# A change to a kernel

A Trainium2 kernel in raw Bass. Each change is traced through the code before it is run; then its result is given, and at the end why.

## The inputs

From the reference program:

~~~python
D_MODEL = 1024
BATCH = 1
SEQ = 512
DEPTH = 1
CTX_LEN = 256
GRID_W = 64
HEAD_DIM = 128
N_Q_HEADS = D_MODEL // HEAD_DIM
N_KV_HEADS = N_Q_HEADS // 4
GQA_GROUP = N_Q_HEADS // N_KV_HEADS
ROPE_AXIS_DIM = HEAD_DIM // 2
ROPE_THETA = 10000.0
Q_BLOCK = 128
CONV_DIM = D_MODEL
CONV_WIDTH = 31
PEER_HEADS = 8
PEER_N_KEYS = 128
PEER_EXPERTS = PEER_N_KEYS * PEER_N_KEYS
PEER_TOPK = 16
PEER_KEY_DIM = 256
PEER_HALF = PEER_KEY_DIM // 2
PEER_CHUNK = 128
N_MOD = 6
EPS = 1e-6
Q_W = N_Q_HEADS * HEAD_DIM
KV_W = N_KV_HEADS * HEAD_DIM
IN_SPLITS = (Q_W, Q_W + KV_W, Q_W + 2 * KV_W, Q_W + 2 * KV_W + 2 * CONV_DIM, Q_W + 2 * KV_W + 2 * CONV_DIM + D_MODEL)
IN_W = IN_SPLITS[-1] + D_MODEL
N_MIXERS = 4
HEAD_DIM_2 = 64
N_Q_HEADS_2 = D_MODEL // HEAD_DIM_2
N_KV_HEADS_2 = 4
GQA_GROUP_2 = N_Q_HEADS_2 // N_KV_HEADS_2
ATTN_Q_DIM = N_Q_HEADS_2 * HEAD_DIM_2
ATTN_KV_DIM = N_KV_HEADS_2 * HEAD_DIM_2
ATTN_IN_DIM = ATTN_Q_DIM + 2 * ATTN_KV_DIM
SWA_WINDOW = 128
def setup_inputs(seed=0):
    out = dict(first_inputs(seed))
    for name, value in second_inputs(seed + 1).items():
        if name != "x":
            out[name + "_2"] = value
    return out
def setup_inputs(seed=0):
    import zlib
    import numpy as np
    out = dict(_drawn_inputs(seed))
    spreads = {}
    factors = {'ctx': 4.949,
     'b_mod': 3.969,
     'norm1_g': 2.966,
     'q_norm_g': 8.0,
     'k_norm_g': 8.0,
     'conv_b': 8.0,
     'conv_ln_g': 3.062,
     'conv_ln_b': 8.0,
     'norm_mix_2': 5.83,
     'norm_ffn_2': 4.054,
     'swa_sinks_2': 30.808}
    for name, (base, spread) in spreads.items():
        noise = np.random.default_rng([zlib.crc32(name.encode()), seed]).standard_normal(out[name].shape)
        drawn = base * np.exp(spread * noise) if base else spread * noise
        out[name] = __import__('jax').numpy.asarray(drawn.astype(out[name].dtype))
    for name, factor in factors.items():
        out[name] = (out[name] * factor).astype(out[name].dtype)
    return out
~~~

## The kernel

This version passes the check below. Parts that the changes do not touch are left out, as marked.

~~~python
from contextlib import ExitStack
import concourse.bass as bass
from concourse import mybir
F32 = mybir.dt.float32
F32R = mybir.dt.float32r
BF16 = mybir.dt.bfloat16
U32 = mybir.dt.uint32
ACT = mybir.ActivationFunctionType
ALU = mybir.AluOpType
AX = mybir.AxisListType
P = 128
D = 1024
KT = D // P
T = 512
TT = T // P
CTX = 256
S1 = T + CTX
ST = S1 // P
NH, NKV = 8, 2
TAPS = 31
PAD = TAPS // 2
GW = T + 2 * PAD
HP = 16
PH = HP // 2
TOPK = 16
# ... lines 26 to 29 left out
EPS = 1e-6
MOD_N = 6 * KT
RAW_SLOTS = 4
MOD1 = 2 * KT
MOD2A = 3 * KT
MOD_RING = RAW_SLOTS
U = MOD1
KV = U + 2 * KT
Q = KV + 4
# ... lines 39 to 47 left out
GU = SO + KT
DN = GU + 2 * FT
PANELS = DN + FT
TOPS_AT = (13, 21, 30, 39, 49, 59, 71, 83)
RAW = RAW_SLOTS
# ... lines 53 to 58 stand in the diff
                  ("conv_b", KT), ("ln_g", KT), ("ln_b", KT), ("q_g", 1), ("k_g", 1), ("mix", KT), ("ffn", KT),
                  ("final2", KT), ("c", 2 * KT), ("sinks", NH2), ("slopes", NH2), ("ident", P), ("ones", P),
                  ("perm", P), ("iota", P), ("zero", 1)):
    SMALL[_name] = (_at, _n)
    _at += _n
SMALL_N = _at
ARENA = 20736
A_G = 0
A_CONV = A_G + KT * GW
A_K = A_CONV + KT * T
# ... lines 69 to 76 left out
A_QN = A_SIN + T
A_ROT = A_QN + 2 * T
A_VF = A_ROT + 2 * T
A_P = A_X
# ... lines 81 to 83 left out
A_FOLD = A_MOD2 + RAW_SLOTS * D
# ... lines 85 to 92 left out
A_TK = A_IJ + 64 * TOPK
# ... lines 94 to 107 left out
def build(nc, panels, mod2_d, small, xT_d, ctxT_d, rope_d, keys_d, dist_d, w_d, ge_d, out):
    with ExitStack() as ctx:
# ... lines 110 to 117 left out
        a_hi = sb("a_hi", [P, KT, T], F32R)
        a_lo = sb("a_lo", [P, KT, T], F32R)
        b_hi = sb("b_hi", [P, KT, T], F32R)
        b_lo = sb("b_lo", [P, KT, T], F32R)
        sm = sb("sm", [P, SMALL_N])
        mod = sb("mod", [P, MOD_N, 2])
        gs1 = sb("gs1", [P, KT])
        gs1c = sb("gs1c", [P, KT])
        gs2 = sb("gs2", [P, KT])
        c_act = sb("c_act", [P, KT, 2])
        token = sb("token", [P, TT + 1])
        tiny = sb("tiny", [P, 64])
        sq = sb("sq", [P, 2, T])
        rstd = sb("rstd", [P, T])
        nt = sb("nt", [P, 2, T])
        ar = sb("ar", [P, ARENA])
        ps = ctx.enter_context(nc.psum_tensor("ps", [P, 8, T], F32))
# ... lines 135 to 144 left out
        def col(name, i=0, n=1):
            at = SMALL[name][0] + i
            return sm[:, at:at + n]
        ident, ones, perm = col("ident", 0, P), col("ones", 0, P), col("perm", 0, P)
        f32 = lambda ap: ap.bitcast(F32)
        def sems(names):
            return [sem(n) for n in names.split()]
# ... lines 152 to 154 left out
        used = sem("used")
        bank_done = sem("bank_done")
        bank_free = sem("bank_free")
        small_in, x_in, ctx_in, rope_in, keys_in, dist_in, out_written = sems(
# ... lines 159 to 161 left out
        c_ready, folds, folds2, summed2, mod_done = sems("c_ready folds folds2 summed2 mod_done")
        sq_ready, sq_used, rt_ready, rstd_ready, nt_ready, nhi_ready, h_ready = sems(
            "sq_ready sq_used rt_ready rstd_ready nt_ready nhi_ready h_ready")
        x_ready = sem("x_ready")
        gate_ready, pair_done, co_mul = sems("gate_ready pair_done co_mul")
# ... lines 167 to 175 stand in the diff
        qk_ready, s_ready, s_done, soft_d, soft_e, picks, pick_ready = sems(
            "qk_ready s_ready s_done soft_d soft_e picks pick_ready")
        zeros_ready, zero_out = sems("zeros_ready zero_out")
        scattered = [sem(f"scattered{t}") for t in range(TT)]
        ge_out = [sem(f"ge_out{i}") for i in range(4)]
        wg_in = [sem(f"wg_in{i}") for i in range(4)]
        z_ready, zhi_ready, zlo_ready, y_done, y1_ready = sems("z_ready zhi_ready zlo_ready y_done y1_ready")
        v2_feat, v2_turned, v2_done = sems("v2_feat v2_turned v2_done")
        sc2, bias2, mx2, nmx2, e2, snk2, den2, rec2, pn2, pt2, ptc2, pv2, ohi2, o2 = sems(
            "sc2 bias2 mx2 nmx2 e2 snk2 den2 rec2 pn2 pt2 ptc2 pv2 ohi2 o2")
        act_done, dhi_ready, dlo_ready, y2_done, out_done = sems("act_done dhi_ready dlo_ready y2_done out_done")
        g_pad = area(A_G, KT, GW)
        conv = area(A_CONV, KT, T)
        kT = area(A_K, NKV, S1)
# ... lines 190 to 196 stand in the diff
        fold1 = nt[:, :, :].rearrange("p a b -> p (a b)").rearrange("p (s c n) -> p s c n", s=4, c=2)
        mod2_ring = area(A_MOD2, RAW, D)
        fold2 = area(A_FOLD, 8, P)
        gate_c = area(A_GATE, KT, T)
        cos, sin = area(A_COS, T), area(A_SIN, T)
        q_n = area(A_QN, 2, T)
        q_rot = area(A_ROT, 2, T)
        prob = area(A_P, TT, S1)
# ... lines 205 to 223 left out
        def r_of(g):
            return g - U if g < EV else g - U - NK
# ... lines 226 to 228 left out
        def _(sp):
# ... lines 230 to 240 left out
            def load_mod(h):
                at = slice(MOD_RING + h * RAW, MOD_RING + (h + 1) * RAW)
# ... lines 243 to 261 left out
            sp.wait_ge(zeros_ready, 1)
            for n in range(ZEROS):
                rows_ = slice(n * NK // ZEROS, (n + 1) * NK // ZEROS)
                sp.dma_start(w_d[rows_].rearrange("i j t -> j i t"),
                             rstd[:, :].unsqueeze(1).to_broadcast([P, NK // ZEROS, T])).then_inc(zero_out, 16)
            with sp.Fori((AO + RAW - KV) // 4, (GC + RAW - KV) // 4) as i:
                for u in range(4):
                    load_dyn(i, KV, u)
            def load_mod2(n, slot):
                sp.dma_start(mod2_ring[:, slot, :], mod2_d[bass.ds(n, 1)].rearrange("a p n -> (a p) n")).then_inc(mod2_in[slot], 16)
            sp.wait_ge(o_ready, NH + 2)
# ... lines 273 to 279 stand in the diff
            for n in range(2 * KT):
                load_dyn(0, GC + RAW + n, 0)
                if n in behind:
                    next_mod2(behind[n])
            for u in range(4):
                load_dyn(0, WO + RAW, u)
# ... lines 286 to 289 left out
            sp.wait_ge(h_ready, 3 * KT)
            sp.dma_start(keys, keys_d).then_inc(keys_in, 16)
# ... lines 292 to 323 left out
        def _(pe):
            def panel(g, u, bank, hi, lo, free, ready=None):
                pe.wait_ge(lo_ready, g + (1 - U))
                pe.wait_ge(bank_free, free)
                for k in range(KT):
                    if ready:
                        pe.wait_ge(ready[0], ready[1] + k + 1)
                    w_h = whi[:, u % SPLIT, k * P:(k + 1) * P]
                    w_l = wlo[:, u % SPLIT, k * P:(k + 1) * P]
                    pe.matmul(bank, w_h, hi[:, k, :], start=(k == 0), stop=False)
                    pe.matmul(bank, w_h, lo[:, k, :], start=False, stop=False)
                    last = pe.matmul(bank, w_l, hi[:, k, :], start=False, stop=(k == KT - 1))
                last.then_inc(used, 1)
            def strips(first, count, hi, lo, after=None, ready=None):
                def four(i, ready=None):
                    for u in range(4):
                        panel(i * 4 + (first + u), u, ps[:, u, :], hi, lo, i * 4 + (r_of(first) + u + 1), ready if u == 0 else None)
                        if after:
                            after(i, u)
                    if after:
                        after(i, 4)
                four(0, ready)
                if count > 4:
                    with pe.Fori(1, count // 4) as i:
                        four(i)
# ... lines 349 to 359 left out
                return after
            def mod_panel(n, src):
                for k in range(KT):
                    last = pe.matmul(ps[:, 7, 2 * n:2 * n + 2], src[:, k * P:(k + 1) * P], c_act[:, k, :],
                                     start=(k == 0), stop=(k == KT - 1))
# ... lines 365 to 371 stand in the diff
            pe.wait_ge(c_ready, 1)
            for n in range(MOD_RING):
                pe.wait_ge(landed[n], 16)
                mod_panel(n, raw[:, n, :])
            mod_sums(0)
            norm_stats(0)
            pe.wait_ge(mod_in[2], 16)
            for n in range(MOD_RING + 2 * RAW, MOD1):
# ... lines 380 to 390 left out
            def head_stats(n, slot, width=T):
                pe.wait_ge(ksq, n + 1)
                if not isinstance(n, int) or n:
                    pe.wait_ge(krt, n)
                pe.matmul(ps[:, 4, 0:width], ones, sq[:, slot, 0:width], start=True, stop=True).then_inc(kstat, 1)
            def head_rot(m, slot, normed):
                pe.wait_ge(kn, normed)
                if not isinstance(m, int) or m:
                    pe.wait_ge(ksin, m)
                pe.matmul(ps[:, 5, :], perm, q_n[:, slot, :], start=True, stop=True).then_inc(krot, 1)
            def kv_panel(u):
                g = KV + u
                pe.wait_ge(lo_ready, g + (1 - U))
                pe.wait_ge(bank_free, r_of(g) + 1)
                for k in range(KT):
                    split3(ps[:, u, :], u, k, a_hi[:, k, :], a_lo[:, k, :], k == 0, k == KT - 1)
                for k in range(KT):
                    if u == 0:
# ... lines 409 to 414 stand in the diff
                    pe.wait_ge(v_feat_ready, 4)
                else:
                    pe.wait_ge(v_done, 1)
                for s in range(ST):
                    last = pe.transpose(ps[:, 6 + s // 3, (s % 3) * P:(s % 3 + 1) * P],
                                        v_feat[:, u, s * P:(s + 1) * P], ident)
                last.then_inc(v_turned, 1)
            kv_panel(0)
            kv_panel(1)
            head_stats(0, 0)
            kv_panel(2)
            head_rot(0, 0, 1)
            head_stats(1, 1, CTX)
            kv_panel(3)
            head_stats(2, 0)
            def q_after(i, u):
# ... lines 431 to 468 stand in the diff
                for j in range(ST):
# ... lines 470 to 486 stand in the diff
                    hi, lo = (a_hi, a_lo) if u % 2 == 0 else (b_hi, b_lo)
                    panel(i * 4 + (AO + u), u, ps[:, u, :], hi, lo, i * 4 + (r_of(AO) + u + 1))
            def gate_panel(k):
                panel(GC + k, k % 4, ps[:, k % 4, :], a_hi, a_lo, r_of(GC) + k + 1)
            gate_panel(0)
            pe.wait_ge(tap_done, 5 * TAPS)
            pe.wait_ge(tap5_done, TAPS)
            pe.wait_ge(tap6_done, TAPS)
            pe.wait_ge(pool_tap, TAPS)
            for k in range(KT):
                last = pe.matmul(ps[:, 4, :], ones, conv[:, k, :], start=(k == 0), stop=(k == KT - 1))
            last.then_inc(cv_sum, 1)
            gate_panel(1)
            gate_panel(2)
            for k in range(KT):
                pe.wait_ge(cv_sq, k + 1)
                pe.matmul(ps[:, 5, :], ones, sq[:, k % 2, :], start=(k == 0), stop=(k == KT - 1)).then_inc(cv_used, 1)
# ... lines 504 to 510 stand in the diff
                panel(CO + k, k % 4, ps[:, k % 4, :], b_hi, b_lo, r_of(CO) + k + 1, (cv_ready, 0) if k == 0 else None)
                for pair in ((k,) if k < 4 else (2 * k - 4, 2 * k - 3)):
                    mod2_sums(pair, 6)
            strips(WO, KT, a_hi, a_lo, stats_after(2), (m_ready, 0))
            norm_stat(2, KT - 1)
            for pair in range(MOD2A // 2, (MOD_N - MOD1) // 2):
                mod2_sums(pair, 6)
            def key_scores(i, u):
                for v in ((u - 1,) if 0 < u < 4 else (3,) if u == 4 else ()):
# ... lines 520 to 526 left out
                    for t in range(TT):
                        last = pe.matmul(ps[:, 4 + v, t * P:(t + 1) * P], q_key[:, v % 2, t * P:(t + 1) * P],
# ... lines 529 to 559 left out
            for u in range(2):
                pe.wait_ge(v2_feat, u + 1)
                for s in range(TT):
                    last = pe.transpose(ps[:, 4 + u, s * P:(s + 1) * P], v2_feat_sb[:, u, s * P:(s + 1) * P], ident)
# ... lines 564 to 568 left out
            def swa_scores(n):
# ... lines 570 to 573 left out
                for r in range(4):
                    dst = ps[:, 2 * (n % 2) + r // 2, (r % 2) * 256 + (P if b == 0 else 0):(r % 2) * 256 + 256]
                    last = pe.matmul(dst, q2[rows_, kt * 4 + r, b * P:(b + 1) * P],
                                     k2[rows_, kt, max(b - 1, 0) * P:(b + 1) * P], start=True, stop=True)
                last.then_inc(sc2, 1)
            def swa_turn(n):
# ... lines 580 to 584 left out
                for s in tiles:
                    for r in range(4):
                        last = pe.transpose(ps[:, 4 + s, r * P:(r + 1) * P], s2[:, n % 3, r * 256 + s * P:r * 256 + (s + 1) * P], ident)
                last.then_inc(pt2, 1)
            def swa_values(n):
# ... lines 590 to 596 left out
                for s in tiles:
                    last = pe.matmul(ps[rows_, 6 + n % 2, :], v2[:, b - 1 + s, kv * HD2:(kv + 1) * HD2], p2T[:, s, :],
# ... lines 599 to 623 left out
        def _(act):
# ... lines 625 to 630 left out
            def step(i, first, u):
                hi_next(i, first, u)
                act.wait_ge(used, i * 4 + (first + u + 1))
# ... lines 634 to 644 left out
            def norm_hi(n, dst, shift, width=T):
                for k in range(KT):
                    act.wait_ge(nt_ready, n * KT + k + 1)
                    act.activation(dst[:, k, 0:width], nt[:, k % 2, 0:width], ACT.Identity, bias=shift(k)).then_inc(nhi_ready, 1)
            act.wait_ge(small_in, 16)
            c_in = col("c", 0, 2 * KT).rearrange("p (a b) -> p a b", b=2)
            act.activation(c_act[:, :, :], c_in, ACT.Silu).then_inc(c_ready, 1)
# ... lines 652 to 654 left out
            norm_sq(1, x_ctx, CTX, rstd_c)
            hi(U, 0)
            norm_hi(0, a_hi, lambda k: mod[:, k, 0:1])
            def gates(first, count, bank_of):
                with act.Fori(0, count // 4) as i:
                    for u in range(4):
# ... lines 661 to 668 stand in the diff
                act.wait_ge(kstat, n + 1)
                if not isinstance(n, int) or n:
                    act.wait_ge(kn, n)
                act.activation(rstd[:, 0:width], ps[:, 4, 0:width], ACT.Sqrt, bias=EPS, scale=1.0 / P).then_inc(krt, 1)
            hi_next(0, KV, 0)
            hi_next(0, KV, 1)
            act.wait_ge(pair_done, KT)
            act.wait_ge(used, KV + 1)
            head_sq(0, 0, ps[:, 0, :])
            hi_next(0, KV, 2)
            act.wait_ge(used, KV + 2)
            head_sq(1, 1, ps[:, 6, 0:CTX], CTX)
            head_rt(0)
            head_sq(2, 0, ps[:, 1, :])
            hi_next(0, KV, 3)
            head_rt(1, CTX)
# ... lines 685 to 731 stand in the diff
                if panel_:
                    hi_next(k // 4, GC, k % 4)
                if gate:
                    act.wait_ge(used, GC + k + 1)
                    act.wait_ge(cv_sum, 1)
                    act.activation(gate_c[:, k, :], ps[:, k % 4, :], ACT.Sigmoid).then_inc(bank_free, 1)
            def conv_act(k):
# ... lines 739 to 741 left out
                act.activation(sq[:, k % 2, :], nt[:, k % 2, :], ACT.Silu, bias=col("ln_b", k), scale=col("ln_g", k)).then_inc(cv_act, 1)
# ... lines 743 to 847 left out
            def swa_exp(n):
                o = 16 * (n % 3)
                act.wait_ge(nmx2, 2 * (n + 1))
                for r in range(4):
                    act.activation(s2[:, n % 3, r * 256:(r + 1) * 256], s2[:, n % 3, r * 256:(r + 1) * 256], ACT.Exp,
                                   bias=tiny[:, o + 4 + r:o + 5 + r], accum_out=tiny[:, o + 8 + r:o + 9 + r]).then_inc(e2, 1)
# ... lines 854 to 901 left out
        def _(dve):
# ... lines 903 to 909 left out
            def step(i, first, u):
                lo_next(i, first, u)
                dve.wait_ge(used, i * 4 + (first + u + 1))
# ... lines 913 to 916 left out
            def norm_apply(m, src, gain, shift, hi_, lo_, width=T, r=rstd[:, :]):
                def low(k):
                    dve.wait_ge(nhi_ready, m * KT + k + 1)
                    dve.scalar_tensor_tensor(lo_[:, k, 0:width], nt[:, k % 2, 0:width], shift(k), f32(hi_[:, k, 0:width]),
                                             ALU.add, ALU.subtract).then_inc(h_ready, 1)
                for k in range(KT):
                    if k >= 2:
                        low(k - 2)
                        dve.wait_ge(h_ready, m * KT + k - 1)
                    elif m:
                        dve.wait_ge(h_ready, m * KT)
                    dve.scalar_tensor_tensor(nt[:, k % 2, 0:width], src[:, k, 0:width], gain(k), r,
                                             ALU.mult, ALU.mult).then_inc(nt_ready, 1)
                low(KT - 2)
                low(KT - 1)
            def fold(chains_, sem_, base):
# ... lines 933 to 951 stand in the diff
                n, cs = last - first, src.shape[-1] // (last - first)
                dve.tensor_tensor(mod[:, first:last, 0:cs], src.rearrange("p (n c) -> p n c", c=cs),
                                  col("b_mod", first, n).unsqueeze(2).to_broadcast([P, n, cs]), ALU.add).then_inc(mod_done, 1)
                dve.wait_ge(mod_done, 1 if first == 0 else 4)
                for dst, at, c, gname in gains:
                    dve.scalar_tensor_tensor(dst[:, :], mod[:, at:at + KT, c], 1.0, col(gname, 0, KT), ALU.add, ALU.mult).then_inc(mod_done, 1)
            dve.wait_ge(used, U)
            add_bias(ps[:, 7, 0:2 * MOD1], 0, MOD1, ((gs1, KT, 0, "norm1"), (gs1c, KT, 1, "norm1")))
            dve.sem_inc(bank_free, BANKS)
            dve.sem_inc(o_ready, 2)
            dve.wait_ge(mod_done, 3)
            norm_apply(0, x, lambda k: gs1[:, k:k + 1], lambda k: mod[:, k, 0:1], a_hi, a_lo)
            def tap(tile, j, done_, n, first):
                at = slice(tile, tile + 1) if isinstance(tile, int) else bass.ds(tile, 1)
                src = g_pad[:, at, j:j + T] if isinstance(j, int) else g_pad[:, at, bass.ds(j, T)]
                w = sm[:, bass.ds(tile * TAPS + j + SMALL["conv_w"][0], 1)]
                acc = conv[:, at, :]
                if first:
                    b = sm[:, bass.ds(tile + SMALL["conv_b"][0], 1)]
                    dve.tensor_scalar(acc, src, w, b, ALU.mult, ALU.add).then_inc(done_, 1)
                else:
# ... lines 973 to 990 stand in the diff
                dve.wait_ge(krstd, n + 1)
                dve.scalar_tensor_tensor(dst, src, gain, rstd[:, 0:width], ALU.mult, ALU.mult).then_inc(kn, 1)
                dve.wait_ge(kn, n + 1)
            def head_turn(m, slot, dst):
                dve.tensor_tensor(q_rot[:, 0, :], q_n[:, slot, :], cos, ALU.mult).then_inc(kcos, 1)
                dve.wait_ge(krot, m + 1)
                dve.tensor_tensor(q_rot[:, 1, :], ps[:, 5, :], sin, ALU.mult).then_inc(ksin, 1)
                dve.wait_ge(kcos, m + 1)
# ... lines 999 to 1005 stand in the diff
            head_norm(1, ps[:, 6, 0:CTX], col("k_g"), kT[:, 0, T:S1], CTX)
            head_turn(0, 0, kT[:, 0, 0:T])
            head_norm(2, ps[:, 1, :], col("k_g"), q_n[:, 1, :])
            dve.sem_inc(bank_free, 1)
            for u in range(2):
                dve.tensor_copy(v_feat[:, u, 0:T], ps[:, 2 + u, :]).then_inc(v_feat_ready, 1)
                dve.tensor_copy(v_feat[:, u, T:S1], ps[:, 7, u * CTX:(u + 1) * CTX]).then_inc(v_feat_ready, 1)
            dve.wait_ge(v_feat_ready, 4)
            dve.sem_inc(bank_free, 2)
            head_norm(3, ps[:, 6, CTX:2 * CTX], col("k_g"), kT[:, 1, T:S1], CTX)
            head_turn(1, 1, kT[:, 1, 0:T])
            def take_values(u):
# ... lines 1018 to 1079 stand in the diff
                dve.wait_ge(gate_ready, KT + p + 1)
# ... lines 1081 to 1098 stand in the diff
            for k in range(KT):
                dve.tensor_tensor(conv[:, k, :], conv[:, k, :], nt[:, 0, :], ALU.subtract).then_inc(cv_xc, 1)
            for pair in range(3):
                fold_pair(pair)
            dve.wait_ge(cv_rt, 1)
            dve.reciprocal(rstd[:, :], rstd[:, :]).then_inc(cv_rstd, 1)
# ... lines 1105 to 1195 left out
            C = TT
# ... lines 1197 to 1202 left out
            more = area(A_TK + 2 * C * 256, TOPK)
# ... lines 1204 to 1211 left out
            def pair_tops(h):
# ... lines 1213 to 1229 left out
                for c in range(2):
                    by = i1u[:, first + c * TT:first + (c + 1) * TT, :]
# ... lines 1232 to 1352 left out
            def swa_bias(n):
# ... lines 1354 to 1362 left out
                for r in range(4):
                    h = 8 * kt + 4 * half + r
                    at = P if b == 0 else 0
# ... lines 1366 to 1386 left out
            def swa_lo(n):
# ... lines 1388 to 1390 left out
                at = slice(b * P, (b + 1) * P)
# ... lines 1392 to 1474 left out
def kernel(**inputs):
# ... lines 1476 to 1511 left out
    perm = np.zeros((P, P), f)
    for d in range(P):
        first = d % half < quarter
# ... lines 1515 to 1524 left out
        "q_g": tiles(a["q_norm_g"][0]), "k_g": tiles(a["k_norm_g"][0]), "mix": tiles(a["norm_mix_2"][0]),
# ... lines 1526 to 1544 left out
~~~

## The check

Each version is built for the chip and then run in the instruction-level simulator with its race detector on. The run must end, and the outputs must be finite and agree with the reference within bounds. A version can fail by a data race, a semaphore race, a deadlock, NaN or inf, wrong values, a read of memory that it has not written, or a refusal by the build. The simulator fills memory that was never written with NaN and refuses most reads of bytes that still belong to an earlier tile.

## Change 1, to the kernel above

~~~diff
--- before.py
+++ after.py
@@ -53,6 +53,7 @@
 SPLIT = 2
 BANKS = 4
 ZEROS = 32
+ATT = NH * TT
 SMALL = {}
 _at = 0
 for _name, _n in (("b_mod", MOD_N), ("norm1", KT), ("norm2", KT), ("final1", KT), ("conv_w", KT * TAPS),
@@ -167,9 +168,10 @@
         pad_ready, tap_done, tap5_done, tap6_done, pool_mul, pool_tap = sems(
             "pad_ready tap_done tap5_done tap6_done pool_mul pool_tap")
         ksq, kstat, krt, krstd, kn, krot, kcos, ksin, k_done = sems("ksq kstat krt krstd kn krot kcos ksin k_done")
+        qn_ready, qsq, qstat, qrt, qrec, qscale = sems("qn_ready qsq qstat qrt qrec qscale")
         v_feat_ready, v_turned, v_done = sems("v_feat_ready v_turned v_done")
-        qs_ready, sc_ready, top_ready, mx_ready, p_ready, rs_ready, pn_ready, pt_ready, pt_done, pv_ready, ohi_ready, o_ready = sems(
-            "qs_ready sc_ready top_ready mx_ready p_ready rs_ready pn_ready pt_ready pt_done pv_ready ohi_ready o_ready")
+        sc_ready, top_ready, mx_ready, p_ready, rs_ready, pn_ready, pt_ready, pt_done, pv_ready, ohi_ready, o_ready = sems(
+            "sc_ready top_ready mx_ready p_ready rs_ready pn_ready pt_ready pt_done pv_ready ohi_ready o_ready")
         cv_sum, cv_mu, cv_xc, cv_sq, cv_used, cv_rt, cv_rstd, cv_t, cv_act, cv_hi, cv_ready = sems(
             "cv_sum cv_mu cv_xc cv_sq cv_used cv_rt cv_rstd cv_t cv_act cv_hi cv_ready")
         mhi_ready, m_ready = sems("mhi_ready m_ready")
@@ -190,7 +192,7 @@
         v_tok = area(A_V, ST, 2 * P)
         qT = area(A_Q, NH, T)
         v_feat = area(A_VF, NKV, S1)
-        q_slot = nt
+        q_scale = tiny[:, 16:16 + NH * TT]
         x_ctx = area(A_XCTX, KT, CTX)
         rstd_c = area(A_XCTX + KT * CTX, CTX)
         mod_panels = area(A_MOD, MOD1 - MOD_RING, D)
@@ -273,7 +275,7 @@
             for n in range(4):
                 load_mod2(n, n)
             def next_mod2(pair):
-                sp.wait_ge(folds2, (pair + 1) * 2 * KT)
+                sp.wait_ge(folds2, (pair + 1) * KT)
                 for n in (2 * pair + 4, 2 * pair + 5):
                     load_mod2(n, n % 4)
             behind = {1: 0, 2: 1, 3: 2, 7: 3, 8: 4, 9: 5, 10: 6, 11: 7, 12: 8, 13: 9, 14: 10, 15: 11}
@@ -365,7 +367,7 @@
                 last.then_inc(used, 1)
             def mod_sums(h):
                 for n in range(MOD_RING + h * RAW, MOD_RING + (h + 1) * RAW):
-                    pe.wait_ge(folds, (n - MOD_RING + 1) * 2 * KT)
+                    pe.wait_ge(folds, ((n - MOD_RING) // 2 + 1) * 2 * KT)
                     for c in range(2):
                         last = pe.matmul(ps[:, 7, 2 * n + c:2 * n + c + 1], fold1[:, n % 4, c, :], ones[:, 0:1], start=True, stop=True)
                     last.then_inc(used, 1)
@@ -409,6 +411,17 @@
                         pe.wait_ge(h_ready, KT + k + 1)
                     last = split3(ps[:, 6 + u // 2, u % 2 * CTX:(u % 2 + 1) * CTX], u, k, b_hi[:, k, 0:CTX], b_lo[:, k, 0:CTX], k == 0, k == KT - 1)
                 last.then_inc(used, 1)
+            def q_rot(h):
+                pe.wait_ge(qn_ready, h + 1)
+                pe.wait_ge(ksin, h + 2)
+                pe.matmul(ps[:, 5, :], perm, q_n[:, h % 2, :], start=True, stop=True).then_inc(krot, 1)
+            def q_stats(h):
+                pe.wait_ge(qsq, h + 1)
+                if h == 0:
+                    pe.wait_ge(krt, 4)
+                for t in range(TT):
+                    last = pe.matmul(ps[:, 4, h * TT + t:h * TT + t + 1], sq[:, h % 2, t * P:(t + 1) * P], ones[:, 0:1], start=True, stop=True)
+                last.then_inc(qstat, 1)
             def turn_values(u):
                 if u == 0:
                     pe.wait_ge(kn, 4)
@@ -431,38 +444,40 @@
                 h = i * 4 + u
                 if u == 4:
                     return
-                if not isinstance(h, int) or h:
-                    head_rot(h, u % 2, h + 3)
-                if isinstance(h, int) and h == 0:
+                if h == 0:
                     head_stats(3, 1, CTX)
-                else:
-                    head_stats(h + 3, (u + 1) % 2)
-                if isinstance(h, int) and 2 <= h < 4:
+                if h == 1:
+                    head_rot(1, 1, 4)
+                if h:
+                    q_rot(h - 1)
+                    q_stats(h - 1)
+                if 2 <= h < 4:
                     turn_values(h - 2)
-            strips(Q, NH, a_hi, a_lo, q_after)
-            head_rot(NH, 0, NH + 3)
-            head_stats(NH + 3, 1)
-            head_rot(NH + 1, 1, NH + 4)
+            for h in range(NH):
+                panel(Q + h, h, ps[:, h % 4, :], a_hi, a_lo, r_of(Q) + h + 1)
+                q_after(h // 4, h % 4)
+            q_rot(NH - 1)
+            q_stats(NH - 1)
             pe.wait_ge(v_done, NKV)
             pe.wait_ge(bank_free, r_of(AO) + 4)
-            def att_scores(i, s):
-                hu, t = s // TT % 2, s % TT
-                b = 2 * (t % 2)
-                if t == 0:
-                    pe.wait_ge(qs_ready, i * 2 + (s // TT + 1))
-                pe.matmul(ps[:, b, :], q_slot[:, hu, t * P:(t + 1) * P], kT[:, hu, 0:T], start=True, stop=True)
-                pe.matmul(ps[:, b + 1, 0:CTX], q_slot[:, hu, t * P:(t + 1) * P], kT[:, hu, T:S1], start=True,
+            def att_scores(n):
+                i, hu, t = n // (2 * TT), n // TT % 2, n % TT
+                h, b = i + NH // 2 * hu, 2 * (t % 2)
+                if n == 0:
+                    pe.wait_ge(k_done, 2 + NH)
+                if n >= 2:
+                    pe.wait_ge(p_ready, n - 1)
+                pe.matmul(ps[:, b, :], qT[:, h, t * P:(t + 1) * P], kT[:, hu, 0:T], start=True, stop=True)
+                pe.matmul(ps[:, b + 1, 0:CTX], qT[:, h, t * P:(t + 1) * P], kT[:, hu, T:S1], start=True,
                           stop=True).then_inc(sc_ready, 1)
-            def att_step(i, s, ahead=True):
-                n = i * (2 * TT) + s
-                hu, t = s // TT, s % TT
+            def att_step(n):
+                i, hu, t = n // (2 * TT), n // TT % 2, n % TT
                 pe.wait_ge(pn_ready, n + 1)
                 for j in range(ST):
                     last = pe.transpose(ps[:, 4 + j // 3, (j % 3) * P:(j % 3 + 1) * P], prob[:, t, j * P:(j + 1) * P], ident)
                 last.then_inc(pt_ready, 1)
-                if ahead:
-                    pe.wait_ge(p_ready, n + 2)
-                    att_scores(i, s + 3)
+                if n + 3 < ATT:
+                    att_scores(n + 3)
                 pe.wait_ge(pt_done, n + 1)
                 if t == 0:
                     pe.wait_ge(o_ready, i * 2 + (hu + 1))
@@ -470,17 +485,10 @@
                     last = pe.matmul(ps[:, 6 + hu, t * P:(t + 1) * P], v_tok[:, j, hu * P:(hu + 1) * P], probT[:, t % 2, j, :],
                                      start=(j == 0), stop=(j == ST - 1))
                 last.then_inc(pv_ready, 1)
-            att_scores(0, 0)
-            att_scores(0, 1)
-            pe.wait_ge(p_ready, 1)
-            att_scores(0, 2)
-            for s in range(2 * TT):
-                att_step(0, s)
-            with pe.Fori(1, NH // 2 - 1) as i:
-                for s in range(2 * TT):
-                    att_step(i, s)
-            for s in range(2 * TT):
-                att_step(NH // 2 - 1, s, s + 3 < 2 * TT)
+            for n in range(3):
+                att_scores(n)
+            for n in range(ATT):
+                att_step(n)
             pe.wait_ge(o_ready, NH + 2)
             with pe.Fori(0, 2 * KT // 4) as i:
                 for u in range(4):
@@ -504,7 +512,7 @@
             for k in range(3, KT):
                 gate_panel(k)
             def mod2_sums(pair, bank):
-                pe.wait_ge(folds2, (pair + 1) * 2 * KT)
+                pe.wait_ge(folds2, (pair + 1) * KT)
                 for n in (2 * pair, 2 * pair + 1):
                     pe.matmul(ps[:, bank, n:n + 1], fold2[:, n % 8, :], ones[:, 0:1], start=True, stop=True).then_inc(summed2, 1)
             for k in range(KT):
@@ -661,8 +669,14 @@
                         step(i, first, u)
                         if u % 2:
                             act.activation(sq[:, u // 2, :], ps[:, bank_of(u), :], ACT.Sigmoid).then_inc(gate_ready, 1)
-            gates(U, 2 * KT, lambda u: u)
-            norm_hi(1, b_hi, lambda k: mod[:, k, 1:2], CTX)
+            for n in range(2 * KT):
+                step(n // 4, U, n % 4)
+                if n % 2:
+                    act.activation(sq[:, n // 2 % 2, :], ps[:, n % 4, :], ACT.Sigmoid).then_inc(gate_ready, 1)
+                if n >= KT:
+                    k = n - KT
+                    act.wait_ge(nt_ready, KT + k + 1)
+                    act.activation(b_hi[:, k, 0:CTX], nt[:, k % 2, 0:CTX], ACT.Identity, bias=mod[:, k, 1:2]).then_inc(nhi_ready, 1)
             def head_sq(n, slot, src, width=T):
                 act.activation(sq[:, slot, 0:width], src, ACT.Square).then_inc(ksq, 1)
             def head_rt(n, width=T):
@@ -685,47 +699,61 @@
             act.wait_ge(kn, 2)
             head_sq(3, 1, ps[:, 6, CTX:2 * CTX], CTX)
             head_rt(2)
-            def q_step(i, u):
-                step(i, Q, u)
-                head_sq(None, u % 2, ps[:, u, :])
-                head_rt(i * 4 + (u + 3), CTX if isinstance(i, int) and i * 4 + u == 0 else T)
-            for u in range(4):
-                q_step(0, u)
-            with act.Fori(1, NH // 4) as i:
-                for u in range(4):
-                    q_step(i, u)
-            head_rt(NH + 3)
-            def att_exp(i, s):
-                t = s % TT
-                act.wait_ge(mx_ready, i * (2 * TT) + (s + 1))
+            for h in range(NH):
+                step(h // 4, Q, h % 4)
+                act.wait_ge(krot, h + 1)
+                act.wait_ge(kcos, h + 1)
+                act.activation(q_n[:, h % 2, :], ps[:, h % 4, :], ACT.Copy, scale=col("q_g")).then_inc(qn_ready, 1)
+                if h < 2:
+                    act.wait_ge(kstat, 3 + h)
+                else:
+                    act.wait_ge(qstat, h - 1)
+                act.activation(sq[:, h % 2, :], ps[:, h % 4, :], ACT.Square).then_inc(qsq, 1)
+                act.wait_ge(qn_ready, h + 1)
+                act.wait_ge(qsq, h + 1)
+                act.sem_inc(bank_free, 1)
+                if h == 0:
+                    head_rt(3, CTX)
+            act.wait_ge(qstat, NH)
+            act.activation(q_scale, ps[:, 4, 0:NH * TT], ACT.Sqrt, bias=EPS, scale=1.0 / P).then_inc(qrt, 1)
+            def att_exp(n):
+                t = n % TT
+                h = n // (2 * TT) + NH // 2 * (n // TT % 2)
+                if n == 0:
+                    act.wait_ge(qscale, 1)
+                act.wait_ge(mx_ready, n + 1)
+                if n >= TT:
+                    act.wait_ge(pt_ready, n - TT + 1)
                 act.activation(prob[:, t, :], ps[:, 2 * (t % 2):2 * (t % 2) + 2, :].rearrange("p a b -> p (a b)")[:, 0:S1],
-                               ACT.Exp, bias=tiny[:, t:t + 1], scale=P ** -0.5, accum_out=tiny[:, 8 + t:9 + t]).then_inc(p_ready, 1)
+                               ACT.Exp, bias=tiny[:, t:t + 1], scale=q_scale[:, h * TT + t:h * TT + t + 1],
+                               accum_out=tiny[:, 8 + t:9 + t]).then_inc(p_ready, 1)
+            def att_norm(n):
+                t = n % TT
+                act.wait_ge(rs_ready, n + 1)
+                act.activation(prob[:, t, :], prob[:, t, :], ACT.Copy, scale=tiny[:, 12 + t:13 + t]).then_inc(pn_ready, 1)
             def att_out(m, h, hu):
                 act.wait_ge(pv_ready, (m + 1) * TT)
-                act.activation(b_hi[:, bass.ds(h, 1), :] if not isinstance(h, int) else b_hi[:, h, :], ps[:, 6 + hu, :],
-                               ACT.Copy).then_inc(ohi_ready, 1)
-            def att_step(i, s, ahead=True):
-                n = i * (2 * TT) + s
-                hu, t = s // TT, s % TT
-                if ahead:
-                    att_exp(i, s + 1)
+                act.activation(b_hi[:, h, :], ps[:, 6 + hu, :], ACT.Copy).then_inc(ohi_ready, 1)
+            def att_step(n):
+                i, hu, t = n // (2 * TT), n // TT % 2, n % TT
+                if n + 2 < ATT:
+                    att_exp(n + 2)
                 act.wait_ge(pt_ready, n + 1)
-                if not isinstance(n, int) or n >= 2:
+                if n >= 2:
                     act.wait_ge(pv_ready, n - 1)
                 act.activation(probT[:, t % 2, :, :].rearrange("p (a s) n -> p a s n", a=2),
                                ps[:, 4:6, 0:3 * P].rearrange("p a (s n) -> p a s n", n=P), ACT.Copy).then_inc(pt_done, 1)
+                if n + 1 < ATT:
+                    att_norm(n + 1)
                 if t == 0 and hu:
                     att_out(i * 2, i, 0)
-                elif t == 0 and (not isinstance(i, int) or i):
+                elif t == 0 and i:
                     att_out(i * 2 - 1, i + (NH // 2 - 1), 1)
-            att_exp(0, 0)
-            for s in range(2 * TT):
-                att_step(0, s)
-            with act.Fori(1, NH // 2 - 1) as i:
-                for s in range(2 * TT):
-                    att_step(i, s)
-            for s in range(2 * TT):
-                att_step(NH // 2 - 1, s, s + 1 < 2 * TT)
+            att_exp(0)
+            att_exp(1)
+            att_norm(0)
+            for n in range(ATT):
+                att_step(n)
             att_out(NH - 1, NH - 1, 1)
             gates(AO, 2 * KT, lambda u: u - 1)
             def gate_step(k, panel_=True, gate=True):
@@ -933,19 +961,20 @@
                 count = len(chains_)
                 for k in range(KT):
                     for c, (dst, src, cond) in enumerate(chains_):
-                        w, by = src[:, k * P:(k + 1) * P], c_act[:, k, cond:cond + 1]
+                        w, by = src[:, :, k * P:(k + 1) * P], c_act[:, k, cond:cond + 1]
                         if k == 0:
                             dve.tensor_scalar(dst, w, by, None, ALU.mult).then_inc(sem_, 1)
                         else:
                             dve.wait_ge(sem_, base + ((k - 1) * count + c + 1))
                             dve.scalar_tensor_tensor(dst, w, by, dst, ALU.mult, ALU.add).then_inc(sem_, 1)
             dve.wait_ge(c_ready, 1)
-            for n in range(MOD_RING, MOD_RING + 2 * RAW):
+            for n in range(MOD_RING, MOD_RING + 2 * RAW, 2):
                 if n % 4 == 0:
                     dve.wait_ge(mod_in[n // 4 - 1], 16)
                 if n >= MOD_RING + RAW:
-                    dve.wait_ge(used, n - RAW + 1)
-                fold([(fold1[:, n % 4, c, :], mod_panels[:, n - MOD_RING, :], c) for c in range(2)], folds, (n - MOD_RING) * 2 * KT)
+                    dve.wait_ge(used, n - RAW + 2)
+                at = slice(n - MOD_RING, n - MOD_RING + 2)
+                fold([(fold1[:, n % 4:n % 4 + 2, c, :], mod_panels[:, at, :], c) for c in range(2)], folds, (n - MOD_RING) * KT)
             norm_rstd(0)
             norm_rstd(1, rstd_c)
             def add_bias(src, first, last, gains):
@@ -973,18 +1002,36 @@
                     dve.wait_ge(done_, n)
                     dve.scalar_tensor_tensor(acc, src, w, acc, ALU.mult, ALU.add).then_inc(done_, 1)
             dve.wait_ge(pad_ready, 1)
-            with dve.Fori(0, 2) as i:
-                for u in range(KT):
-                    if u % 2:
-                        p = i * (KT // 2) + u // 2
-                        dve.wait_ge(used, i * KT + (U + u + 1))
-                        dve.wait_ge(gate_ready, p + 1)
-                        dve.tensor_tensor(g_pad[:, bass.ds(p, 1), PAD:PAD + T], sq[:, u // 2 % 2, :], ps[:, (u - 1) % 4, :],
-                                          ALU.mult).then_inc(pair_done, 1)
-                        dve.wait_ge(pair_done, p + 1)
-                        dve.sem_inc(bank_free, 2)
-                        for j in range(u // 2 * 8, min(u // 2 * 8 + 8, TAPS)):
-                            tap(i, j, tap_done, i * TAPS + j, j == 0)
+            def ctx_low(k):
+                dve.wait_ge(nhi_ready, KT + k + 1)
+                dve.scalar_tensor_tensor(b_lo[:, k, 0:CTX], nt[:, k % 2, 0:CTX], mod[:, k, 1:2], f32(b_hi[:, k, 0:CTX]),
+                                         ALU.add, ALU.subtract).then_inc(h_ready, 1)
+            def ctx_norm(k):
+                if k >= 2:
+                    dve.wait_ge(h_ready, KT + k - 1)
+                else:
+                    dve.wait_ge(h_ready, KT)
+                dve.scalar_tensor_tensor(nt[:, k % 2, 0:CTX], x_ctx[:, k, :], gs1c[:, k:k + 1], rstd_c, ALU.mult, ALU.mult).then_inc(nt_ready, 1)
+            for p in range(KT):
+                dve.wait_ge(used, U + 2 * p + 2)
+                dve.wait_ge(gate_ready, p + 1)
+                dve.tensor_tensor(g_pad[:, p, PAD:PAD + T], sq[:, p % 2, :], ps[:, 2 * p % 4, :], ALU.mult).then_inc(pair_done, 1)
+                dve.wait_ge(pair_done, p + 1)
+                dve.sem_inc(bank_free, 2)
+                i, first = p // 4, p % 4 * 8
+                for j in range(first, min(first + 4, TAPS)):
+                    tap(i, j, tap_done, i * TAPS + j, j == 0)
+                if 3 <= p < 7:
+                    if p > 3:
+                        ctx_low(2 * p - 7)
+                    ctx_norm(2 * p - 6)
+                for j in range(first + 4, min(first + 8, TAPS)):
+                    tap(i, j, tap_done, i * TAPS + j, j == 0)
+                if 3 <= p < 7:
+                    ctx_low(2 * p - 6)
+                    ctx_norm(2 * p - 5)
+                if p == 7:
+                    ctx_low(KT - 1)
             def head_norm(n, src, gain, dst, width=T):
                 dve.wait_ge(krt, n + 1)
                 dve.reciprocal(rstd[:, 0:width], rstd[:, 0:width]).then_inc(krstd, 1)
@@ -999,7 +1046,6 @@
                 dve.wait_ge(ksin, m + 1)
                 dve.tensor_tensor(dst, q_rot[:, 0, :], q_rot[:, 1, :], ALU.add).then_inc(k_done, 1)
                 dve.wait_ge(k_done, m + 1)
-            norm_apply(1, x_ctx, lambda k: gs1c[:, k:k + 1], lambda k: mod[:, k, 1:2], b_hi, b_lo, CTX, rstd_c)
             dve.wait_ge(rope_in, 16)
             head_norm(0, ps[:, 0, :], col("k_g"), q_n[:, 0, :])
             dve.sem_inc(bank_free, 1)
@@ -1018,62 +1064,60 @@
                 dve.wait_ge(v_turned, u + 1)
                 dve.tensor_copy(v_tok[:, :, u * P:(u + 1) * P].rearrange("p (a s) n -> p a s n", a=2),
                                 ps[:, 6:8, 0:3 * P].rearrange("p a (s n) -> p a s n", n=P)).then_inc(v_done, 1)
-            def q_step(i, u):
-                head_norm(i * 4 + (u + 4), ps[:, u, :], col("q_g"), q_n[:, u % 2, :])
-                dve.sem_inc(bank_free, 1)
-                head_turn(i * 4 + (u + 2), u % 2, qT[:, bass.ds(i * 4 + u, 1), :])
-            for u in range(4):
-                q_step(0, u)
-                if u < 2:
-                    take_values(u)
-            with dve.Fori(1, NH // 4) as i:
-                for u in range(4):
-                    q_step(i, u)
-            def att_queries(h, hu):
-                dve.tensor_copy(q_slot[:, hu, :], qT[:, bass.ds(h, 1), :] if not isinstance(h, int) else qT[:, h, :]).then_inc(qs_ready, 1)
-            def att_max(i, s):
-                n = i * (2 * TT) + s
-                t = s % TT
+            for h in range(NH):
+                dve.wait_ge(qn_ready, h + 1)
+                head_turn(h + 2, h % 2, qT[:, h, :])
+                for j in range(4 * h, min(4 * h + 4, TAPS)):
+                    tap(2, j, tap_done, j + 2 * TAPS, j == 0)
+                if h < 2:
+                    take_values(h)
+            dve.wait_ge(qrt, 1)
+            dve.reciprocal(q_scale, q_scale).then_inc(qrec, 1)
+            dve.wait_ge(qrec, 1)
+            dve.tensor_scalar(q_scale, q_scale, P ** -0.5, None, ALU.mult).then_inc(qscale, 1)
+            def att_max(n):
+                t = n % TT
+                h = n // (2 * TT) + NH // 2 * (n // TT % 2)
                 dve.wait_ge(sc_ready, n + 1)
                 dve.tensor_reduce(tiny[:, 4 + t:5 + t], ps[:, 2 * (t % 2):2 * (t % 2) + 2, :].rearrange("p a b -> p (a b)")[:, 0:S1],
                                   AX.X, ALU.max).then_inc(top_ready, 1)
                 dve.wait_ge(top_ready, n + 1)
-                dve.tensor_scalar(tiny[:, t:t + 1], tiny[:, 4 + t:5 + t], -(P ** -0.5), None, ALU.mult).then_inc(mx_ready, 1)
+                if n == 0:
+                    dve.wait_ge(qscale, 1)
+                if n >= TT:
+                    dve.wait_ge(p_ready, n - TT + 1)
+                dve.scalar_tensor_tensor(tiny[:, t:t + 1], tiny[:, 4 + t:5 + t], -1.0, q_scale[:, h * TT + t:h * TT + t + 1],
+                                         ALU.mult, ALU.mult).then_inc(mx_ready, 1)
             def att_lo(m, h, hu):
                 dve.wait_ge(ohi_ready, m + 1)
-                at = bass.ds(h, 1) if not isinstance(h, int) else slice(h, h + 1)
-                dve.tensor_tensor(b_lo[:, at, :], ps[:, 6 + hu, :].unsqueeze(1), f32(b_hi[:, at, :]), ALU.subtract).then_inc(o_ready, 1)
-            def att_step(i, s, ahead=True, more=True):
-                n = i * (2 * TT) + s
-                hu, t = s // TT, s % TT
+                dve.tensor_tensor(b_lo[:, h, :], ps[:, 6 + hu, :], f32(b_hi[:, h, :]), ALU.subtract).then_inc(o_ready, 1)
+            def att_recip(n):
+                t = n % TT
                 dve.wait_ge(p_ready, n + 1)
+                if n >= TT:
+                    dve.wait_ge(pn_ready, n - TT + 1)
                 dve.reciprocal(tiny[:, 12 + t:13 + t], tiny[:, 8 + t:9 + t]).then_inc(rs_ready, 1)
-                dve.wait_ge(rs_ready, n + 1)
-                dve.tensor_scalar(prob[:, t, :], prob[:, t, :], tiny[:, 12 + t:13 + t], None, ALU.mult).then_inc(pn_ready, 1)
-                if t == 0 and hu == 0:
-                    att_queries(i + NH // 2, 1)
-                elif t == 0 and more:
-                    att_queries(i + 1, 0)
-                if ahead:
-                    att_max(i, s + 2)
-                if not isinstance(n, int) or n < TAPS:
-                    tap(2, n, tap_done, n + 2 * TAPS, isinstance(n, int) and n == 0)
-                    tap(6, n, tap6_done, n, isinstance(n, int) and n == 0)
+            def att_step(n):
+                i, hu, t = n // (2 * TT), n // TT % 2, n % TT
+                if n + 1 < ATT:
+                    att_recip(n + 1)
+                if n < TAPS:
+                    tap(3, n, tap_done, n + 3 * TAPS, n == 0)
+                if n + 3 < ATT:
+                    att_max(n + 3)
+                if n < TAPS:
+                    tap(6, n, tap6_done, n, n == 0)
                 if t == 1 and hu:
                     att_lo(i * 2, i, 0)
-                elif t == 1 and (not isinstance(i, int) or i):
+                elif t == 1 and i:
                     att_lo(i * 2 - 1, i + (NH // 2 - 1), 1)
             dve.memset(rstd[:, :], 0.0).then_inc(zeros_ready, 1)
-            att_queries(0, 0)
-            att_max(0, 0)
-            att_max(0, 1)
-            for s in range(2 * TT):
-                att_step(0, s)
-            with dve.Fori(1, NH // 2 - 1) as i:
-                for s in range(2 * TT):
-                    att_step(i, s)
-            for s in range(2 * TT):
-                att_step(NH // 2 - 1, s, s + 2 < 2 * TT, False)
+            for n in range(3):
+                att_max(n)
+                if n == 1:
+                    att_recip(0)
+            for n in range(ATT):
+                att_step(n)
             att_lo(NH - 1, NH - 1, 1)
             for p in range(KT):
                 dve.wait_ge(used, AO + 2 * p + 2)
@@ -1081,18 +1125,16 @@
                 dve.tensor_tensor(merged[:, p, :], sq[:, p % 2, :], ps[:, 2 * p % 4 + 1, :], ALU.mult).then_inc(co_mul, 1)
                 dve.wait_ge(co_mul, p + 1)
                 dve.sem_inc(bank_free, 2)
-                for n in range(4):
-                    for j in (p % 4 * 8 + 2 * n, p % 4 * 8 + 2 * n + 1):
-                        if j < TAPS:
-                            tap(3 + p // 4, j, tap_done, (3 + p // 4) * TAPS + j, j == 0)
-                    if p * 4 + n < TAPS:
-                        tap(5, p * 4 + n, tap5_done, p * 4 + n, p * 4 + n == 0)
+                for j in range(4 * p, min(4 * p + 4, TAPS)):
+                    tap(4, j, tap_done, 4 * TAPS + j, j == 0)
+                    tap(5, j, tap5_done, j, j == 0)
             def fold_pair(pair):
                 if pair >= 4:
                     dve.wait_ge(summed2, 2 * (pair - 3))
                 for n in (2 * pair, 2 * pair + 1):
                     dve.wait_ge(mod2_in[n % 4], (n // 4 + 1) * 16)
-                fold([(fold2[:, n % 8, :], mod2_ring[:, n % 4, :], 0) for n in (2 * pair, 2 * pair + 1)], folds2, pair * 2 * KT)
+                n = 2 * pair
+                fold([(fold2[:, n % 8:n % 8 + 2, :], mod2_ring[:, n % 4:n % 4 + 2, :], 0)], folds2, pair * KT)
             dve.wait_ge(cv_sum, 1)
             dve.tensor_scalar(nt[:, 0, :], ps[:, 4, :], 1.0 / D, None, ALU.mult).then_inc(cv_mu, 1)
             dve.wait_ge(cv_mu, 1)
~~~

### Trace

1. The diff, hunk by hunk.
- `ATT = 32`. New semaphores `qn_ready qsq qstat qrt qrec qscale`; `qs_ready` is gone.
- `q_scale = tiny[:, 16:48]` replaces `q_slot = nt`.
- The folds take two panels per instruction, with new counts for `folds` and `folds2`.
- PE: `q_rot(h)` (bank 5) and `q_stats(h)` (bank 4), an unrolled Q loop, and attention indexed by flat n.
- ACT: the context `b_hi` work is interleaved with the U gates. In Q it writes `q_n` and `sq` and increments `bank_free`. Attention gains `att_norm`.
- DVE: context norm is interleaved with the taps, `head_norm` is gone from Q, tile 2 taps move into Q, tile 3 into attention, and tile 4 stays in the AO loop.

2. Folds: are the counts right? Two chains of 8 steps give 16 increments per pair. The base `(n - MOD_RING) * KT` is 0, 16, 32, 48 for n = 4, 6, 8, 10. PE waits `((n - MOD_RING) // 2 + 1) * 2 * KT`, which is 16 for n = 4 and 5, and 64 for n = 11. For n = 8 DVE waits `used` 6, that is, both sums of n = 4 and 5, before rewriting slots 0 and 1. `folds2` has one chain and 8 per pair, and both `mod2_sums` and `next_mod2` wait `(pair + 1) * KT`. The slices `n % 4:n % 4 + 2` start at 0 or 2 and stay inside four slots. Counts agree.

3. Context norm: can ACT and DVE block each other? ACT at n = 8 waits `nt_ready` 9. DVE does `ctx_norm(0)` at p = 3, which needs `used` U+8 and `gate_ready` 4, both met by n = 7. ACT at n = 9 issues gate 5 and then waits `nt_ready` 10, which DVE gives at the end of p = 3 after `ctx_low(0)`. At p = 6 come `ctx_low(5)`, `ctx_norm(6)`, `ctx_low(6)` and `ctx_norm(7)`; at p = 7 `ctx_low(7)`. All eight are covered, and each `nt` slot is rewritten only after `h_ready` `KT + k - 1`. No cycle.

4. Q arithmetic and stats. `q_n` is the raw head times `q_g`. `q_stats` puts each token's sum of squares into bank 4, column `h * TT + t`, so `q_scale` after sqrt, reciprocal and `P ** -0.5` is one value per token on the partition axis. `att_exp` uses it as its per-partition scale, and the bias is minus the maximum times the same scale, which is positive. That equals normalising before the scores, because rotation is linear. `tiny` has 64 columns, and 0 to 15 belong to the other statistics. Values hold.

5. Q buffers. `sq[h % 2]`: h = 0 waits `kstat` 3 (slot 0's last stat), h = 1 waits 4, and h = 2 waits `qstat` 1. `q_n`: h = 0 waits `krot` 1 and `kcos` 1; h = 2 waits `krot` 3, which is `q_rot(0)`, and `kcos` 3. Bank 5: `q_rot(h)` waits `ksin` h+2. Bank 4: `q_stats(0)` waits `krt` 4, after `head_rt(3)` has read it. These close one by one.

6. Who frees banks 0 to 3 in Q? Formerly DVE made every `bank_free` increment from U through Q, in its own order. Now ACT has `act.sem_inc(bank_free, 1)` after reading head h, while DVE still frees the KV banks. Can ACT's first increment come before DVE's last KV ones?

After `dve.sem_inc(bank_free, BANKS)` the value is 4. The U phase adds 16, giving 20. KV adds 1 after `head_norm(0)`, 1 after `head_norm(2, ps[:, 1, :], ...)`, and 2 after the `v_feat` copies. Panel Q+h waits `r_of(Q) + h + 1` = 21 + h. Panel Q+0 needs 21: KV0 freed. Panel Q+1 writes bank 1 and needs 22: meant to be KV1 freed.

7. What does ACT know at h = 0? It waits `used` Q+1, `krot` 1, `kcos` 1, `kstat` 3, then its own `qn_ready` and `qsq`. `kcos` 1 comes from the first instruction of `head_turn(0, 0, ...)`. In DVE order that stands before the rest of that turn, before `head_norm(2)`, and before its `dve.sem_inc(bank_free, 1)`. ACT's earlier waits are `kn` 2 at most. So nothing printed orders DVE's KV1 increment before ACT's Q+0 increment. The bodies of `hi_next` are left out.

The value 22 can therefore be reached as 21 plus KV1 from DVE, or as 21 plus Q0 from ACT.

8. Does PE have another wait between panel Q+0 and panel Q+1 that covers it? `q_after` at h = 0 only runs `head_stats(3, 1, CTX)`, which waits `ksq` 4 and `krt` 3. `ksq` 4 follows `kn` 2; `krt` 3 is `head_rt(2)`, which comes before DVE's `head_norm(2)` rather than after it. `lo_ready` covers weights. Nothing there says that DVE has read `ps[:, 1, :]`. With ACT's increment first, PE could overwrite bank 1 under DVE's read. The Trainium skill's overview says engines run in parallel and synchronise only through semaphores, so the queue orders give nothing across engines.

The usual timing favours DVE: panel Q+0 has 24 matmuls after `head_stats(2, 0)`, while `head_norm(2)` is two instructions after `head_rt(2)`. So the numbers would probably come out right, yet the wait is ambiguous.

9. Later Q panels: before Q+2, PE passes `head_rot(1, 1, 4)` and `q_rot(0)` with `ksin` 2, which DVE gives after all its KV increments. ACT at h = 1 waits `kcos` 2, likewise after them. Only the wait for panel Q+1 is open.

10. Attention, briefly. `att_scores(n)` waits `p_ready` n-1, so exp n-2 has left its banks. `att_exp(n)` waits `pt_ready` n-3 before rewriting `prob[t]`. The bias column waits `p_ready` n-3, and the reciprocal waits `pn_ready` n-3. Start: DVE max 0, max 1, recip 0, max 2; ACT exp 0, exp 1, norm 0; PE score 2 needs `p_ready` 1. All proceed. At n = 8 PE needs `o_ready` 3, from `att_lo` at DVE n = 5, fed by ACT's `att_out` at n = 4. The end guards `n + 2`, `n + 3` and `n + 1 < ATT` match on the three engines. Bank 4 is overwritten by transposes only after `pn_ready` 1, which descends from `qscale`. It finishes.

11. Taps: `tap_done` runs through tiles 0 to 4 with bases 0, 31, 62, 93 and 124, so PE's `5 * TAPS` is reached; `tap5_done` and `tap6_done` reach 31.

12. Weighing: values, counts and liveness appear sound. The one fault is `bank_free` being raised by ACT for Q0 unordered with DVE's KV1 increment, so that PE's wait of 22 can be met by either. The data race on bank 1 is its consequence and needs an unlikely schedule. The forecast is a semaphore race; if the detector only judges the schedule that ran, the version could pass.

Verdict before the run: it fails with a semaphore race (chance of passing: 27 in 100).

### Result

The version failed with a semaphore race.

~~~text
SemaphoreRace: Activation (I-5384) increments semaphore 108:bank_free from 22 to 23 and is not ordered after PE (I-1206)'s wait for it >= 22, which can be met by DVE (I-7764) (incremented it to 22) and also by this update: on hardware the wait may pass after either.
~~~

## Trying a fix

Steps 6 to 8 found this: ACT's Q+0 `act.sem_inc(bank_free, 1)`, 22 to 23 here, is unordered with the DVE increment meeting PE's wait for 22. It must follow all DVE's KV increments; `kn` 4 proves that, once `head_rt(3, CTX)` stands first.

~~~diff
--- before.py
+++ after.py
@@ -712,7 +712,8 @@
                 act.wait_ge(qn_ready, h + 1)
                 act.wait_ge(qsq, h + 1)
-                act.sem_inc(bank_free, 1)
                 if h == 0:
                     head_rt(3, CTX)
+                    act.wait_ge(kn, 4)
+                act.sem_inc(bank_free, 1)
             act.wait_ge(qstat, NH)
             act.activation(q_scale, ps[:, 4, 0:NH * TT], ACT.Sqrt, bias=EPS, scale=1.0 / P).then_inc(qrt, 1)
~~~

DVE raises `kn` to 4 after its KV increments of 1, 1 and 2, so PE's waits for 21 to 24 are met before ACT's first. Deadlock is the new risk: `head_norm(3)` needs `krt` 4, now issued earlier, and `head_stats(3, 1, CTX)` needs only panel Q+0. Counts and space stay the same. A hidden fault could remain, perhaps an overlap of the moved taps with left-out areas. Chance of passing: 77 in 100.

The patched version passed the check.

The run confirms that `kn` 4 closes the race without deadlock; the patched version was not run on a chip. It cures the fault but gives up an overlap: the Q0 release now also waits for `head_norm(3)`. "It must follow all DVE's KV increments" is too strong, since order after PE's waits would also serve. "needs only panel Q+0" is false: `head_stats(3, 1, CTX)` also waits `ksq` 4 and `krt` 3.

## Why change 1 failed

The rule that decides the case: an increment that a wait did not count is safe when it is ordered after that wait, or after the increments that the wait counted. The message states the first half, and the passing run fits the second. Before the change DVE made all these increments in one order, which protected the lines.

A chip could be harmed: with ACT first, PE may write bank 1 while DVE reads it, which the PSUM page of the Trainium skill calls a collision with wrong reads.

The trace in hindsight. The forecast before the run was right. Step 6 decided it by asking whether ACT's first release could precede DVE's last KV ones; steps 7 and 8 hold. Recounted, 20, 21, 22 and 24 stand. Step 12's doubt, "if the detector only judges the schedule that ran", is settled: DVE did raise the value in that run, and the check still objected. In the patched version PE's wait for 22 also orders DVE's read of bank 1 before panel Q+1. Step 7 noted that the `hi_next` bodies are left out. Who raises `lo_ready` is also unprinted, and step 8 took it to cover only weights; that PE could write bank 1 too early rests on this reading, while the semaphore race is in the message itself.

To carry over. When a change moves some increments of a counting semaphore to another engine, check, for each wait that is meant to be met by the old engine's increments alone and that the waiter does not already know to be met through another wait, that the new engine's first increment is ordered after that wait or after the increments that it counts.
